# A change to a kernel

A Trainium2 kernel in raw Bass. Each change is traced through the code before it is run; then its result is given, and at the end why.

## The inputs

From the reference program:

~~~python
D_MODEL = 1024
BATCH = 1
SEQ = 256
DEPTH = 2
CHUNK = 64
N_MIXERS = 2
N_GLA_LAYERS = (DEPTH + 1) // 2
N_LRU_LAYERS = DEPTH // 2
EPS = 1e-6
GLA_HEADS = 4
GLA_DK = D_MODEL // 2 // GLA_HEADS
GLA_DV = D_MODEL // GLA_HEADS
GLA_QK = GLA_HEADS * GLA_DK
GLA_VD = GLA_HEADS * GLA_DV
GLA_GATE_RANK = 16
GLA_GATE_TAU = 16.0
GLA_IN = 2 * GLA_QK + 2 * GLA_VD + GLA_GATE_RANK
LRU_WIDTH = D_MODEL
LRU_BLOCKS = 4
LRU_BLOCK_W = LRU_WIDTH // LRU_BLOCKS
CONV_W = 4
LRU_C = 8.0
N_EXPERTS = 16
N_GROUPS = 4
EXPERTS_PER_GROUP = N_EXPERTS // N_GROUPS
TOP_K = 2
D_EXPERT = 512
DEPTH_2 = 1
GRID_W = 64
CTX_LEN = 256
CONV_W_2 = 3
M_HEADS = 4
M_HEAD_DIM = 128
M_WIDTH = M_HEADS * M_HEAD_DIM
M_CHUNK = 64
A_HEADS = 4
A_SUB_DIM = 64
A_V_DIM = 2 * A_SUB_DIM
A_WIDTH = A_HEADS * A_V_DIM
Q_BLOCK = 128
ROPE_BASE = 10000.0
ROPE_FREQS = A_SUB_DIM // 4
S_HEADS = 8
S_HEAD_DIM = 64
S_WIDTH = S_HEADS * S_HEAD_DIM
S_GROUPS = 2
S_STATE = 128
S_CHUNK = 64
D_FF = 2816
N_BRANCH = 3
N_MOD = 6
def setup_inputs(seed=0):
    out = dict(first_inputs(seed))
    for name, value in second_inputs(seed + 1).items():
        if name != "x":
            out[name + "_2"] = value
    return out
def setup_inputs(seed=0):
    import zlib
    import numpy as np
    out = dict(_drawn_inputs(seed))
    spreads = {}
    factors = {'lru_b_r': 8.0,
     'lru_b_i': 8.0,
     'norm1_g_2': 3.977,
     'norm2_g_2': 3.55,
     'm_conv_b_2': 64.0,
     'm_igate_b_2': 48.711,
     'm_norm_g_2': 8.0,
     'a_qnorm_g_2': 8.0,
     'a_knorm_g_2': 8.0,
     'a_lambda_2': 8.0,
     'a_subln_g_2': 8.0,
     's_conv_b_2': 8.0,
     's_d_2': 64.0,
     's_norm_g_2': 6.748}
    for name, (base, spread) in spreads.items():
        noise = np.random.default_rng([zlib.crc32(name.encode()), seed]).standard_normal(out[name].shape)
        drawn = base * np.exp(spread * noise) if base else spread * noise
        out[name] = __import__('jax').numpy.asarray(drawn.astype(out[name].dtype))
    for name, factor in factors.items():
        out[name] = (out[name] * factor).astype(out[name].dtype)
    return out
~~~

## The kernel

This version passes the check below. Parts that the changes do not touch are left out, as marked.

~~~python
import math
from contextlib import ExitStack
import numpy as np
import concourse.bass as bass
from concourse import mybir
F32 = mybir.dt.float32
F32R = mybir.dt.float32r
ALU = mybir.AluOpType
ACT = mybir.ActivationFunctionType
AX = mybir.AxisListType.X
P = 128
D = 1024
KT = D // P
T = 256
TT = T // P
TC = 512
EPS = 1e-6
EXPERTS, GROUPS, D_EXPERT = 16, 4, 512
# ... lines 19 to 28 left out
TILES = 5
FEW = 64
SPAN = 4 * P + FEW
def tiles_of(rank):
    return (0, 1) if rank == 0 else (rank + 1,)
def tiles_until(turn):
# ... lines 35 to 40 stand in the diff
    _in = halves("gate", 0, _i) + (halves("down", 3, _i - 1) if _i else []) + halves("up", 0, _i)
    _few = halves("gate", 3, _i) + halves("up", 3, _i)
    MOE_ORDER += _in + halves("down", 0, _i) + _few
    USED += _in + _few + halves("down", 0, _i)
# ... lines 45 to 49 left out
NTH = {key: n for n, key in enumerate(MOE_SPLIT)}
AT = {key: n for n, key in enumerate(MOE_ORDER)}
USED += MOE_ORDER[len(USED):]
USED_AT = {key: n for n, key in enumerate(USED)}
MOD_CHUNKS = 12
RING = 6
# ... lines 56 to 64 left out
SLOT = 2048
C_ID, C_ONE, C_SGN, C_EPS, C_IOTA, C_TRI, C_RANGE, C_SLOT, C_BLK, C_ROT, C_COS, C_SIN, C_FWD, C_BWD, C_END = np.cumsum(
    [0, 128, 128, 1, 1, 4, 16, 4, 5, 128, 128, 256, 256, 128, 128]).tolist()
def constants():
# ... lines 69 to 71 left out
    half = np.arange(P) // SUB
# ... lines 73 to 93 left out
    c[:, C_SLOT:C_SLOT + TILES] = 1 + s[:, None] + P * np.arange(TILES)[None, :]
# ... lines 95 to 109 left out
        self.at = {}
    def __call__(self, sem, by=1):
        self.at[sem.name] = self.at.get(sem.name, 0) + by
# ... lines 113 to 115 left out
class Banks:
    def __init__(self, banks, ready, taken):
        self.banks, self.ready, self.taken, self.n = banks, ready, taken, 0
    def fill(self, pe, ahead=0):
        n = self.n + ahead
        if n >= len(self.banks):
            pe.wait_ge(self.taken, n - len(self.banks) + 1)
        return self.banks[n % len(self.banks)]
    def read(self, eng):
        eng.wait_ge(self.ready, self.n + 1)
        return self.banks[self.n % len(self.banks)]
    def step(self):
        self.n += 1
def build(nc, A, out):
# ... lines 130 to 137 left out
    def plan():
# ... lines 139 to 178 left out
        for j, chunk in enumerate(WITH_HEADS):
# ... lines 180 to 185 left out
        for half in range(2):
# ... lines 187 to 197 left out
    OUT = [g for g, (what, _) in enumerate(SLOTS) if what in ("gla_out", "lru_out")]
    IN_SPLIT = [g for g, (what, _) in enumerate(SLOTS) if what == "gla_in"] + [g for i, g in enumerate(OUT) if i % 4]
    IN_NTH = {g: n for n, g in enumerate(IN_SPLIT)}
    IN_BY_TOKEN = IN_SPLIT[4:8]
    in_high_used = {}
    MOE_AT = [next(i for i, (what, arg) in enumerate(SLOTS) if what == "moe" and arg[0] == layer) for layer in range(2)]
    SPLIT = [g for g, (what, _) in enumerate(SLOTS) if what == "u"][:12]
    SPLIT_NTH = {g: n for n, g in enumerate(SPLIT)}
    BY_TOKEN = SPLIT[4:8]
    freed, high_used = {}, {}
    with ExitStack() as ctx:
        def sb(name, shape):
            return ctx.enter_context(nc.sbuf_tensor(name, shape, F32))
        sems = {}
        def sem(name):
            if name not in sems:
                sems[name] = ctx.enter_context(nc.semaphore(name))
            return sems[name]
        with nc.sbuf_tensor("ring_low", [P, RING, SLOT], F32R) as ring_low:
# ... lines 217 to 221 left out
        with nc.sbuf_tensor("hh_low", [P, KT, TC], F32R) as hh_low:
# ... lines 223 to 230 left out
        with nc.sbuf_tensor("inv_rounded", [P, 4, TC], F32R) as inv_rounded:
            pass
        inv = sb("inv", [P, 4, TC])
# ... lines 234 to 239 left out
        bias_f = sb("bias_f", [P, 1])
        decay = sb("decay", [P, 2])
        lam_p = sb("lam_p", [P, 256])
# ... lines 243 to 248 stand in the diff
        FF_PARTS = FF_W + 6 * SLOT
        MOE_PARTS = 6 * SLOT + 2 * KT * 4 * P + TT * SPAN + 4 * D_EXPERT
        with nc.sbuf_tensor("parts", [P, MOE_PARTS], F32R) as parts:
# ... lines 252 to 262 left out
        with nc.sbuf_tensor("work_rounded", [P, ROOM], F32R) as work_rounded:
# ... lines 264 to 266 left out
        def room(*shape, of=None):
            n = int(np.prod(shape))
            a = (work if of is None else of)[:, used[0]:used[0] + n]
            used[0] += n
            assert used[0] <= ROOM, (used, shape)
            if len(shape) == 1:
                return a
            names = "abcd"[:len(shape)]
            return a.rearrange(f"p ({' '.join(names)}) -> p {' '.join(names)}",
                               **{k: v for k, v in zip(names, shape)})
        def again(at=0):
            used[0] = at
# ... lines 279 to 286 left out
        banks = [ctx.enter_context(nc.psum_tensor(f"bank{i}", [P, 512], F32))[:, :] for i in range(8)]
        def act_banks():
            return Banks(banks[:4], sem("act_tile_ready"), sem("act_tile_taken"))
        def dve_banks():
            return Banks(banks[4:], sem("dve_tile_ready"), sem("dve_tile_taken"))
        rows_from = ROOM - 1024 - ROW_TILES * P
        again(rows_from)
        prow = room(ROW_TILES, P)
        again()
# ... lines 296 to 299 left out
        g_s, g_o = room(CHUNKS, GLA_H, GLA_DV), room(8, T)
        g_gam = room(4, CHUNKS)
        x_in, c_in = [g_s[:, 2 * i:2 * i + 2].rearrange("p n h v -> p n (h v)") for i in range(2)]
        gla_high, gla_h = room(4, D, of=work_rounded), room(KT, T, of=work_rounded)
# ... lines 304 to 309 stand in the diff
                                                             room(2), room(8))
        r_a, r_b, r_rank, r_w, r_den, r_comb = room(8, 16), room(8, 16), room(32), room(32), room(2), room(32)
        r_cnt, r_n, r_gt, r_eq, r_place, r_base, r_at, r_slot = (room(16), room(4), room(16), room(16), room(4), room(4),
                                                                 room(8), room(2))
        r_of, r_comb4, r_scale = room(16), room(8), room(TILES * 4)
# ... lines 315 to 321 stand in the diff
        mod_row = room(2, 512)
        again(0)
        l_g, l_xb, l_x, l_r, l_i, l_a, l_m, l_h = (room(8, T), room(8, T + 3), room(8, T), room(8, T), room(8, T),
                                                   room(8, T), room(8, T), room(8, T))
        again(0)
# ... lines 327 to 330 left out
        again(base2)
# ... lines 332 to 337 left out
        again(0)
        hb_low = room(6, TC, of=work_rounded)
        again(x_at)
        hb_low_end = room(8, TC, of=work_rounded)
        again(qm_at)
        odd_high, hb_high = room(2, D, of=work_rounded), room(KT, TC, of=work_rounded)
        even_high = inv_rounded.rearrange("p (b a) t -> p b (a t)", b=2)
        assert used[0] <= upper
        assert upper + 9 * TC <= ROOM - 1024
        z_i, z_f, z_sp, z_e, z_inc, z_ir, z_fs, z_ms, z_one = [room(TC) for _ in range(9)]
        wp_i = m_qm[:, 0].rearrange("p a t -> p (a t)")[:, 0:KT * 64].rearrange("p (k n) -> p k n", k=KT)
        wp_f = m_qm[:, 1].rearrange("p a t -> p (a t)").rearrange("p (k n) -> p k n", k=KT)
        again(upper)
        a_q, a_k, a_v = room(4, T), room(4, TC), room(4, 512)
        assert used[0] <= ROOM - 1024
        again(base2)
        a_t, a_u, a_p0, a_p1, a_pt, a_o = room(TC), room(TC), room(TC), room(TC), room(2, 4, T), room(4, T)
        a_st = cond_t[:, 0:16].rearrange("p (b n) -> p b n", b=2)
        s_pad, _, s_x, s_xt = room(8, 2, 258), room(4, T), room(8, TC), room(4, 512)
# ... lines 357 to 362 left out
        a_p = ((a_two(a_p0), a_two(a_p1)), (a_two(a_u), inv[:, 0:2, T:TC]))
        again(base2)
# ... lines 365 to 370 left out
        again(16000)
        g_acc, g_tmp = room(8, T), room(T)
        again(upper)
        g_th = room(24, T)
        again(upper)
        merged_low = [room(4, T, of=work_rounded)]
        again(upper + 8 * T)
        merged_low.append(room(4, T, of=work_rounded))
        again(FF_PARTS)
        merged_high = room(8, T, of=work_rounded)
        def merged_part(o, k):
            return merged_low[k // 4][:, k % 4, :] if o else merged_high[:, k, :]
        again(FF_PARTS)
# ... lines 384 to 386 left out
        again(6144)
        gla_y_low = room(KT, T, of=work_rounded)
        again(16424)
        lru_y_low = room(KT, T, of=work_rounded)
# ... lines 391 to 437 left out
        def ring_half(n, b, of=ring):
            g = SPLIT[n]
            w = of[:, g % RING, :].rearrange("p (k n) -> p k n", k=KT)
# ... lines 441 to 444 left out
        def halves_of(n, b):
            return high_half(n, b), ring_half(n, b, of=ring_low)
# ... lines 447 to 452 left out
        def in_ring_half(n, b, of=ring):
            g = IN_SPLIT[n]
            w = of[:, g % RING, :].rearrange("p (k n) -> p k n", k=KT)
# ... lines 456 to 461 left out
        def in_halves_of(n, b):
            return in_high_half(n, b), in_ring_half(n, b, of=ring_low)
        block = ctx.enter_context(nc.Block())
        @block.tensor
        def _(pe):
# ... lines 467 to 480 left out
            def linear(what, to, rhs, n, kt=KT, tiles=2, first=False, after={}):
                w = weights(what, kt)
                for m in range(tiles):
# ... lines 484 to 492 left out
            def by_token(what, to, src, tiles):
                w = weights(what, KT)
                for t in range(tiles):
# ... lines 496 to 500 left out
            def split_linear(to, streams):
                n = SPLIT_NTH[slot[0]]
                slot[0] += 1
                for m in range(2):
# ... lines 505 to 508 left out
                    for k in range(KT):
                        if n == 0 and m == 0:
                            pe.wait_ge(sem("hb_low"), k + 1)
                        for i, (a_, b_) in enumerate(PASSES):
# ... lines 513 to 517 left out
            def split_by_token(to):
                n = SPLIT_NTH[slot[0]]
                slot[0] += 1
                for t in range(4):
                    ps = to.fill(pe)
                    for k in range(KT):
# ... lines 524 to 526 left out
                        for i, (a_, b_) in enumerate(PASSES):
# ... lines 528 to 532 left out
            def in_linear(to, h_of):
                n = IN_NTH[slot[0]]
                slot[0] += 1
                for m in range(2):
# ... lines 537 to 539 left out
                    for k in range(KT):
                        for i, (a_, b_) in enumerate(PASSES):
# ... lines 542 to 546 left out
            def in_by_token(to, h_of):
                n = IN_NTH[slot[0]]
                slot[0] += 1
                for t in range(TT):
                    ps = to.fill(pe)
                    for k in range(KT):
# ... lines 553 to 555 left out
                        for i, (a_, b_) in enumerate(PASSES):
# ... lines 557 to 561 left out
            def norm_sum(parts, n, lhs=ones, each=None):
# ... lines 563 to 565 left out
                for k, part in enumerate(parts):
                    if each is not None:
                        pe.wait_ge(each, c(each))
                    ins = pe.matmul(ps[:, 0:n], lhs, part, start=k == 0, stop=k == len(parts) - 1)
# ... lines 570 to 640 left out
            def residual_split(which, j):
                n = IN_NTH[slot[0]]
                slot[0] += 1
                for m in range(2):
# ... lines 645 to 647 left out
                    for k in range(KT):
                        if j == 1 and m == 0 and k % 4 == 0:
                            pe.wait_ge(sem("y_low"), 2 * which + k // 4 + 1)
                        for i, (a_, b_) in enumerate(PASSES):
# ... lines 652 to 661 left out
            for n, (a_, b_) in enumerate(((0, 0), (1, 0), (0, 1))):
# ... lines 663 to 733 left out
            for i, chunk in enumerate(BEFORE_GLA_OUT[1:]):
# ... lines 735 to 741 left out
            def experts(layer):
# ... lines 743 to 806 left out
                def hidden_in(kind, rank, i):
                    for half in range(2):
                        w = split_at((kind, rank, i, half), 4)
                        for b, tile in enumerate(tiles_of(rank)):
                            bank = banks[2 * b + (kind == "up")]
                            if kind == "up" and half == 0 and b == 1 and i:
                                pe.wait_ge(sem("y_few_added"), few0 + i)
                            for j in range(4):
                                k = 4 * half + j
                                for n, (a_, b_) in enumerate(PASSES):
# ... lines 817 to 819 left out
                def few_in(kind, i):
                    bank = banks[2 * (kind == "up")]
# ... lines 822 to 829 left out
                def y_bank(rank, b, half):
                    return banks[4 + 2 * (b if rank == 0 else (rank - 1) % 2) + half]
                def hidden_out(rank, i):
                    for half in range(2):
                        w = split_at(("down", rank, i, half), 2)
                        for b, tile in enumerate(tiles_of(rank)):
# ... lines 836 to 845 left out
                def few_out(i):
                    pe.wait_ge(sem("few_out"), few0 + i + 1)
                    for half in range(2):
                        w = whole_at(("down", 3, i, half), 2)
                        for j in range(2):
                            q = 2 * half + j
                            for n in range(2):
                                ins = pe.matmul(banks[3][64 * n:64 * n + 64, :],
# ... lines 854 to 856 left out
                def turn_hidden(n, rank):
                    for b, _ in enumerate(tiles_of(rank)):
                        pe.wait_ge(sem("he_ready"), tiles0 + tiles_until(n) + b + 1)
                        for q in range(FT):
                            ins = pe.transpose(banks[2 * b + 1][:, q * P:(q + 1) * P],
                                               he_of(b)[:, q // 2, (q % 2) * P:(q % 2 + 1) * P], ident)
                        ins.then_inc(sem("he_turned"), 1)
                def turn_few(i):
                    pe.wait_ge(sem("few_hidden"), few0 + i + 1)
                    for b in range(2):
# ... lines 867 to 882 stand in the diff
                        bank = banks[4 + f] if rank == 2 else banks[2 + f % 2]
                        for m in range(2):
                            k = 2 * f + m
                            to = bank[:, m * T:(m + 1) * T]
# ... lines 887 to 897 stand in the diff
                    ps = to_dve.fill(pe)
                    for tile in range(TILES):
                        for r in ((slice(0, P),) if tile < 4 else (slice(0, 64), slice(64, P))):
                            n = P if tile < 4 else FEW
# ... lines 902 to 927 left out
                    turn_few(i)
                for n in range(4, 12):
                    rank, i = SPLIT_TURNS[n]
                    pe.wait_ge(sem("silu"), tiles0 + tiles_until(n))
# ... lines 932 to 953 stand in the diff
                        freed[slot[0]] = (sem("parts_used"), base + USED_AT[key] + 1)
                    else:
                        freed[slot[0]] = (sem("low_ready"), lows0 + NTH[key] + 1)
                    slot[0] += 1
# ... lines 958 to 981 left out
            for j, chunk in enumerate(WITH_LRU_GATE):
# ... lines 983 to 987 left out
            for i, chunk in enumerate(BEFORE_LRU_OUT):
# ... lines 989 to 1051 left out
            def spread(to, *rows):
                ps = to.fill(pe)
                for i, (tile, n, r) in enumerate(rows):
# ... lines 1055 to 1095 left out
            def a_scores(n):
                hd, t = n // 2, n % 2
                for sub in range(2):
                    rows = slice(SUB * sub, SUB * sub + SUB)
# ... lines 1100 to 1102 left out
                    marks["a_score", 2 * n + sub] = to_act.n
# ... lines 1104 to 1148 left out
            def s_row_bank(step):
                return banks[4 + (s_first + step % 2) % 4]
            def s_out_bank(hd):
                return banks[4 + (s_first + 2 + hd // 2 % 2) % 4]
            marks["s_row_bank"], marks["s_out_bank"] = s_row_bank, s_out_bank
            def s_rows(step):
# ... lines 1155 to 1158 left out
                for i, (hd, d) in enumerate(((step - 1, 1), (step, 0))):
# ... lines 1160 to 1193 left out
            for half in range(2):
                for y in (y_m, y_a, y_s):
# ... lines 1196 to 1200 left out
                    linear("branch", to_dve, lambda k: y[:, k, :], T, kt=4, tiles=4,
# ... lines 1202 to 1210 left out
            for j in range(4):
                w = split("w_out", KT)
                for m in range(2):
                    ps = to_dve.fill(pe)
                    for k in range(KT):
                        if j == 0 and m == 0:
                            pe.wait_ge(sem("merged_low"), k + 1)
                        for i, (a_, b_) in enumerate(PASSES):
# ... lines 1219 to 1226 left out
            for b in range(4):
                pe.matmul(banks[4 + b][:, :], f_zero[:, 0:P], f_zero[:, :], start=True, stop=False,
                          skip_group_check=True)
            marks["ff"] = to_act.n
            def up(what, first=False):
                w = split(what, KT)
                for m in range(2):
                    ps = to_act.fill(pe)
                    for k in range(KT):
                        if first and m == 0:
                            pe.wait_ge(sem("h_split"), k + 1)
                        for i, (a_, b_) in enumerate(PASSES):
# ... lines 1239 to 1242 left out
            def down(i):
                w = split("ff_down", 2)
                pe.wait_ge(sem("ff_hidden"), 2 * i + 2)
                for q in range(2):
                    for m in range(KT):
                        for a_, b_ in PASSES:
                            ins = pe.matmul(banks[4 + m // 2][:, (m % 2) * T:(m % 2 + 1) * T],
# ... lines 1250 to 1272 left out
        def _(sp):
# ... lines 1274 to 1281 left out
            for g, (what, arg) in enumerate(SLOTS):
# ... lines 1283 to 1310 left out
        def _(act):
            c = Count()
            tiles = act_banks()
# ... lines 1314 to 1316 left out
            def take(dst, src=None, func=ACT.Identity, n=T, parts=P, done=None, **kw):
                ps = tiles.read(act)
                view = ps[0:parts, 0:n] if src is None else src(ps)
                act.activation(dst, view, func, **kw).then_inc(tiles.taken, 1)
                tiles.step()
                if done is not None:
                    act.wait_ge(tiles.taken, tiles.n)
# ... lines 1324 to 1326 left out
            def inverse(count, n=T, at=0, load=True):
                if load:
                    log_tables()
                ps = tiles.read(act)
                ins = act.activation(lnt[:, 0:n], ps[:, 0:n], ACT.Ln, bias=eps, scale=1.0 / count)
                ins.then_inc(tiles.taken, 1)
                tiles.step()
                act.wait_ge(tiles.taken, tiles.n)
                a(act.activation(inv[:, inv_n[0] % 4, at:at + n], lnt[:, 0:n], ACT.Exp, scale=-0.5), s["norm_inv"])
                inv_n[0] += 1
            def inverses(n, count):
                log_tables()
                first = inv_n[0]
                for i in range(n):
                    ps = tiles.read(act)
                    act.activation(inv[:, (first + i) % 4, 0:T], ps[:, 0:T], ACT.Ln, bias=eps, scale=1.0 / count)                        .then_inc(tiles.taken, 1)
                    tiles.step()
                for i in range(n):
                    act.wait_ge(tiles.taken, tiles.n - n + 1 + i)
                    at = inv[:, (first + i) % 4, 0:T]
# ... lines 1347 to 1353 left out
            def shift_in(shift):
                for k in range(KT):
                    act.wait_ge(sem("h_scaled"), c(sem("h_scaled")))
                    act.activation(hh[:, k, T:TC], hh[:, k, T:TC], ACT.Identity, bias=shift[:, k:k + 1])\
                        .then_inc(sem("h_ready"), 1)
                    c(sem("h_ready"))
            def high_half_in(n, b):
# ... lines 1361 to 1367 left out
                act.activation(high_half(n, b), ring_half(n, b), ACT.Identity).then_inc(sem("half_high"), 1)
            def round_in(dst, shift):
                for k in range(KT):
# ... lines 1371 to 1373 left out
                    act.activation(dst[:, k, :], hh[:, k, T:TC], ACT.Identity, bias=shift[:, k:k + 1])\
                        .then_inc(sem("h_rounded"), 1)
            def in_high_halves(n):
                g = IN_SPLIT[n]
                act.wait_ge(landed[g % RING], 16 * (g // RING + 1))
                for b in range(2):
                    if n >= 2:
                        act.wait_ge(*in_high_used[n - 2, b])
                    act.activation(in_high_half(n, b), in_ring_half(n, b), ACT.Identity).then_inc(sem("in_half_high"), 1)
            residual_in = lambda which: lambda k: (sem("dve_tile_taken"), marks["residual", which, k])
            put_taken = lambda layer: lambda k: (sem("put_taken"), 16 * layer + 12 + k // 2 + 1)
            def out_highs(which, src, ready, chunks=()):
                for half in range(2):
                    act.wait_ge(ready, half + 1)
                    at = slice(4 * half, 4 * half + 4)
                    act.activation(out_part(0, which)[:, at, :], src[:, at, :], ACT.Identity).then_inc(sem("y_high"), 1)
# ... lines 1390 to 1419 left out
            act.activation(low_rank_parts[:, 0], w_lr[:, :, :], ACT.Identity).then_inc(sem("low_rank_high"), 1)
# ... lines 1421 to 1472 left out
            def experts(layer):
# ... lines 1474 to 1479 left out
                marks["scores", layer] = tiles.n
                for i in range(4):
                    t, b = i // 2, i % 2
                    act.wait_ge(sem("dve_tile_ready"), marks["rows", layer, i])
                    act.activation(token_rows[:, 0, t, :, 64 * b:64 * b + 64].rearrange("p j f -> p f j"),
                                   marks["row_bank", layer, i].rearrange("p (f j) -> p f j", j=KT), ACT.Identity)\
# ... lines 1486 to 1490 left out
                def high(kind, rank, i, half):
# ... lines 1492 to 1498 left out
                    act.activation(moe_w[:, n % 3, 0, :], ring[:, g % RING, :], ACT.Identity)\
                        .then_inc(sem("high_ready"), 1)
                def tanh_of(n):
                    rank, i = SPLIT_TURNS[n]
                    act.wait_ge(sem("parts_used"), base + USED_AT["gate", rank, i, 1] + 1)
                    for b, _ in enumerate(tiles_of(rank)):
                        act.activation(th_of(b), two(banks[2 * b]), ACT.Tanh, scale=0.5).then_inc(sem("gate_tanh"), 1)
                def tanh_few(i):
                    act.wait_ge(sem("parts_used"), base + USED_AT["gate", 3, i, 1] + 1)
                    act.activation(th_few, banks[0][:, 0:256], ACT.Tanh, scale=0.5).then_inc(sem("few_tanh"), 1)
                def he_high(n):
                    for b, _ in enumerate(tiles_of(SPLIT_TURNS[n][0])):
                        act.wait_ge(sem("he_turned"), tiles0 + tiles_until(n) + b + 1)
                        act.activation(he_t[:, b, 0, :], banks[2 * b + 1][:, :], ACT.Identity)\
                            .then_inc(sem("he_high"), 1)
                def few_copy(i):
                    act.wait_ge(sem("few_turned"), few0 + i + 1)
                    act.activation(he_few_t, banks[1][:, 0:256], ACT.Identity).then_inc(sem("few_out"), 1)
                def y_copy(rank):
                    act.wait_ge(sem("parts_used"), base + USED_AT["down", rank, 3, 1] + 1)
# ... lines 1519 to 1525 stand in the diff
                        take(xg[:, 0, j, :], n=512)
                    if half == 0:
                        take(x_few, lambda ps: ps.rearrange("p (j c) -> p j c", j=KT))
# ... lines 1529 to 1600 left out
            for k in range(KT):
                act.wait_ge(sem("h_ready"), c.now(sem("h_ready")) - KT + k + 1)
                act.activation(hb_high[:, k, :], hh[:, k, :], ACT.Identity).then_inc(sem("hb_high"), 1)
# ... lines 1604 to 1672 left out
            def a_exps(n):
                for sub in range(2):
                    act.wait_ge(sem("a_max"), 2 * n + sub + 1)
                    take(a_p[n % 2][sub], a_two, func=ACT.Exp, bias=a_st[:, n % 2, 2 + sub:3 + sub], scale=SUB ** -0.5,
                         accum_out=a_st[:, n % 2, 4 + sub:5 + sub])
                marks["a_exp", n] = tiles.n
# ... lines 1679 to 1702 left out
            marks["s_xt"] = tiles.n
# ... lines 1704 to 1712 left out
            for step in range(S_H + 1):
                if step < S_H:
                    s_exps(step + 1)
                    for _ in range(2 if step == 0 else 1):
# ... lines 1717 to 1719 left out
            def high(n):
# ... lines 1721 to 1726 left out
                act.activation(w_parts[:, n % 3, 0, :], ring[:, g % RING, :], ACT.Identity)\
# ... lines 1728 to 1730 left out
            for k in range(KT):
                act.wait_ge(sem("merged"), k + 1)
                act.activation(merged_high[:, k, :], g_acc[:, k, :], ACT.Identity).then_inc(sem("merged_high"), 1)
# ... lines 1734 to 1741 left out
            for k in range(KT):
                act.wait_ge(sem("h_scaled"), c(sem("h_scaled")))
                act.activation(h_parts[:, 0, k, :], hh[:, k, T:TC], ACT.Identity, bias=mods[:, 2, 24 + k:25 + k])\
# ... lines 1745 to 1761 left out
        def _(dve):
            c = Count()
            tiles = dve_banks()
# ... lines 1765 to 1776 left out
            def take():
                return tiles.read(dve)
            def took(ins):
                ins.then_inc(tiles.taken, 1)
                tiles.step()
                dve.wait_ge(tiles.taken, tiles.n)
            inv_n = [0]
            def inverse():
                dve.wait_ge(s["norm_inv"], inv_n[0] + 1)
                i = inv[:, inv_n[0] % 4, :]
                inv_n[0] += 1
                return i
            mul, add, sub, mx = ALU.mult, ALU.add, ALU.subtract, ALU.max
# ... lines 1790 to 1827 left out
            def in_low_halves(n):
                for b in range(2):
                    dve.wait_ge(sem("in_half_high"), 2 * n + b + 1)
                    dve.tensor_tensor(in_ring_half(n, b, of=ring_low), in_ring_half(n, b),
                                      in_high_half(n, b).bitcast(F32), sub).then_inc(sem("in_half_low"), 1)
            def out_lows(which, src):
                for half in range(2):
                    dve.wait_ge(sem("y_high"), 2 * which + half + 1)
                    at = slice(4 * half, 4 * half + 4)
                    dve.tensor_tensor(out_part(1, which)[:, at, :], src[:, at, :], out_part(0, which)[:, at, :].bitcast(F32), sub)\
                        .then_inc(sem("y_low"), 1)
                for n in range(2):
                    in_low_halves(12 + 3 * which + n)
            def low_in(high, shift, before):
                for k in range(KT):
                    dve.wait_ge(sem("h_rounded"), before + k + 1)
                    dve.scalar_tensor_tensor(out=hh_low[:, k, T:TC], in0=hh[:, k, T:TC], scalar=shift[:, k:k + 1],
                                             in1=high[:, k, :].bitcast(F32), op0=add, op1=sub)\
# ... lines 1846 to 1855 left out
            tt(low_rank_parts[:, 1], w_lr[:, :, :], low_rank_parts[:, 0].bitcast(F32), sub, done=sem("low_rank_parts"))
# ... lines 1857 to 1870 left out
            tt(g_z, g_z, g_l, sub)
# ... lines 1872 to 1878 left out
            for j in range(4):
                lc = g_l[:, j, :].rearrange("p (n t) -> p n t", n=CHUNKS)
                tt(lc, lc, g_gam[:, j, :].unsqueeze(2).to_broadcast([P, CHUNKS, 64]), sub,
# ... lines 1882 to 1945 left out
            def experts(layer):
# ... lines 1947 to 1966 left out
                def rows_low(i):
# ... lines 1968 to 1971 left out
                    ins = dve.tensor_tensor(token_rows[:, 1, t, :, at].rearrange("p j f -> p f j"),
                                            ps.rearrange("p (f j) -> p f j", j=KT),
                                            token_rows[:, 0, t, :, at].rearrange("p j f -> p f j").bitcast(F32), sub)
# ... lines 1975 to 1992 left out
                of = r_of.rearrange("p (r g) -> p r g", r=4)
                tt(of, r_place.unsqueeze(1).to_broadcast([P, 4, 4]), steps.unsqueeze(2).to_broadcast([P, 4, 4]),
                   ALU.is_equal)
                tt(of, of, steps.unsqueeze(1).to_broadcast([P, 4, 4]), mul)
                v(dve.tensor_reduce(r_eq[:, 0:4], of, AX, add))
# ... lines 1998 to 2030 left out
                def low(kind, rank, i, half):
# ... lines 2032 to 2034 left out
                    dve.tensor_tensor(moe_w[:, n % 3, 1, :], ring[:, (MOE_AT[layer] + AT[key]) % RING, :],
                                      moe_w[:, n % 3, 0, :].bitcast(F32), sub).then_inc(sem("low_ready"), 1)
                def silu(n):
                    for b, _ in enumerate(tiles_of(SPLIT_TURNS[n][0])):
                        dve.wait_ge(sem("gate_tanh"), tiles0 + tiles_until(n) + b + 1)
                        dve.scalar_tensor_tensor(out=th_of(b), in0=th_of(b), scalar=1.0, in1=two(banks[2 * b]),
                                                 op0=add, op1=mul).then_inc(sem("silu"), 1)
                def hidden(n):
                    rank, i = SPLIT_TURNS[n]
                    dve.wait_ge(sem("parts_used"), base + USED_AT["up", rank, i, 1] + 1)
                    for b, tile in enumerate(tiles_of(rank)):
                        at = 4 * tile + i
                        dve.wait_ge(sem("silu"), tiles0 + tiles_until(n) + b + 1)
                        dve.scalar_tensor_tensor(out=he_of(b), in0=th_of(b), scalar=r_scale[:, at:at + 1],
                                                 in1=two(banks[2 * b + 1]), op0=mul, op1=mul)\
                            .then_inc(sem("he_ready"), 1)
                def he_low(n):
                    for b, _ in enumerate(tiles_of(SPLIT_TURNS[n][0])):
                        dve.wait_ge(sem("he_high"), tiles0 + tiles_until(n) + b + 1)
                        dve.tensor_tensor(he_t[:, b, 1, :], banks[2 * b + 1][:, :], he_t[:, b, 0, :].bitcast(F32),
                                          sub).then_inc(sem("he_split"), 1)
                def silu_few(i):
                    dve.wait_ge(sem("few_tanh"), few0 + i + 1)
                    stt(th_few, th_few, 1.0, banks[0][:, 0:256], add, mul)
                def hidden_few(i):
                    dve.wait_ge(sem("parts_used"), base + USED_AT["up", 3, i, 1] + 1)
                    dve.scalar_tensor_tensor(out=he_few, in0=th_few, scalar=r_scale[:, 16 + i:17 + i],
                                             in1=banks[2][:, 0:256], op0=mul, op1=mul).then_inc(sem("few_hidden"), 1)
                def y_few_add(i):
                    dve.wait_ge(sem("parts_used"), base + USED_AT["down", 3, i, 1] + 1)
                    if i == 0:
                        v(dve.tensor_copy(y_few, banks[3][:, :]), sem("y_few_added"))
# ... lines 2067 to 2074 stand in the diff
                            k = 2 * f + m
                            bank = banks[4 + f] if rank == 2 else banks[2 + f % 2]
                            stt(x[:, k, :], bank[:, m * T:(m + 1) * T], mods[:, layer, 40 + k:41 + k],
                                x[:, k, :], mul, add, done=sem("put_taken") if m else s["dve_step"])
                def places():
                    ps = take()
# ... lines 2081 to 2087 stand in the diff
                    took(ins)
                    dve.sem_inc(sem("put_ready"), 1)
                for half in range(2):
                    for j in range(4 * half, 4 * half + 4):
# ... lines 2092 to 2094 left out
                for n in range(12):
                    rank, i = SPLIT_TURNS[n]
                    if n:
                        low("gate", rank, i, 0)
# ... lines 2099 to 2104 stand in the diff
                    if n == 0:
                        places()
                    if n == 0 and layer == 1:
# ... lines 2108 to 2119 stand in the diff
                        hidden(n)
                        silu_few(i)
                        he_low(n)
                        hidden_few(i)
                    else:
                        if n > 4:
                            low("down", *SPLIT_TURNS[n - 1], 0)
                            low("down", *SPLIT_TURNS[n - 1], 1)
                        hidden(n)
# ... lines 2129 to 2135 stand in the diff
            v(dve.memset(l_xb[:, :, 0:3], 0.0))
            lam8, z8 = col("lru_lambda", 0, 8), misc[:, 8:16]
            ts(misc[:, 24:32], col("lru_b_r", 0, 8), 0.5, None, mul)
            ts(misc[:, 32:40], col("lru_b_i", 0, 8), 0.5, None, mul)
# ... lines 2140 to 2208 left out
            def low_halves(n):
                for b in range(2):
                    dve.wait_ge(sem("half_high"), 2 * n + b + 1)
                    dve.tensor_tensor(ring_half(n, b, of=ring_low), ring_half(n, b), high_half(n, b).bitcast(F32), sub)\
# ... lines 2213 to 2216 left out
            for k in range(KT):
                dve.wait_ge(sem("hb_high"), k + 1)
                dve.tensor_tensor(hb_part(1, k), hh[:, k, :].rearrange("p (s t) -> p s t", s=2),
                                  hb_part(0, k).bitcast(F32), sub).then_inc(sem("hb_low"), 1)
# ... lines 2221 to 2246 left out
            tt(row_r[0:64, :], z_e[0:64, T:TC], z_f[0:64, T:TC], sub)
            v(dve.tensor_copy(row_r[64:P, :], z_e[64:P, T:TC]))
            v(dve.tensor_copy(row_m[0:64, :], z_f[0:64, T:TC]))
            tt(z_inc[0:64, :], z_i[0:64, :], z_e[0:64, :], sub)
# ... lines 2251 to 2373 left out
            tt(misc[:, 44:45], misc[:, 43:44], misc[:, 42:43], sub)
            ts(misc[:, 44:45], misc[:, 44:45], -LAM_INIT, None, add)
            def a_most(n):
                for sub_ in range(2):
                    m = 2 * n + sub_
                    dve.wait_ge(sem("act_tile_ready"), marks["a_score", m])
                    v(dve.tensor_reduce(a_st[:, n % 2, sub_:sub_ + 1], banks[(marks["a_score", m] - 1) % 4][:, :], AX, mx))
# ... lines 2381 to 2431 left out
            def s_least(step):
                for i, (hd, d) in enumerate(((step - 1, 1), (step, 0))):
# ... lines 2434 to 2478 left out
            def low(n):
# ... lines 2480 to 2482 left out
                dve.tensor_tensor(w_parts[:, n % 3, 1, :], ring[:, (ff0 + n) % RING, :],
                                  w_parts[:, n % 3, 0, :].bitcast(F32), sub).then_inc(sem("low_ready"), 1)
            def low_of_merged(k):
                dve.wait_ge(sem("merged_high"), k + 1)
                dve.tensor_tensor(merged_part(1, k), g_acc[:, k, :], merged_part(0, k).bitcast(F32), sub)\
# ... lines 2488 to 2519 left out
            for k in range(KT):
                dve.wait_ge(sem("h_high"), k + 1)
                dve.scalar_tensor_tensor(out=h_parts[:, 1, k, :], in0=hh[:, k, T:TC], scalar=mods[:, 2, 24 + k:25 + k],
                                         in1=h_parts[:, 0, k, :].bitcast(F32), op0=add, op1=sub)\
                    .then_inc(sem("h_split"), 1)
            low(6)
            for i in range(FF_PAIRS):
# ... lines 2527 to 2535 left out
                for q in range(2):
# ... lines 2537 to 2542 left out
                    tt(f_parts[:, 1, i % 2, q, :], f_he[:, i % 2, q, :], f_parts[:, 0, i % 2, q, :].bitcast(F32), sub,
                       done=sem("ff_hidden"))
                low(SPLIT_AT[i][2])
            for k in range(KT):
                if k % 2 == 0:
                    dve.wait_ge(sem("ff_done"), k // 2 + 1)
                stt(x[:, k, :], banks[4 + k // 2][:, (k % 2) * T:(k % 2 + 1) * T], mods[:, 2, 40 + k:41 + k],
# ... lines 2550 to 2556 left out
        'w_branch_m_2', 'w_branch_a_2', 'w_branch_s_2', 'w_out_2', 'w_up_2', 'ffn_conv_w_2', 'w_down_2']
def kernel(**inputs):
    import numpy as _np
# ... lines 2560 to 2566 stand in the diff
        a = _np.ascontiguousarray(inputs[name])
        arrays[f"in_{name}_dram"] = a
        args[name] = nc.dram_tensor(f"in_{name}_dram", a.shape, _mybir.dt.from_np(a.dtype), kind="ExternalInput").ap()
    out = nc.dram_tensor("out_0_dram", (1, T, D), F32, kind="ExternalOutput").ap()
# ... lines 2571 to 2573 left out
~~~

## The check

Each version is built for the chip and then run in the instruction-level simulator with its race detector on. The run must end, and the outputs must be finite and agree with the reference within bounds. A version can fail by a data race, a semaphore race, a deadlock, NaN or inf, wrong values, a read of memory that it has not written, or a refusal by the build. The simulator fills memory that was never written with NaN and refuses most reads of bytes that still belong to an earlier tile.

## Change 1, to the kernel above

~~~diff
--- before.py
+++ after.py
@@ -35,6 +35,7 @@
     return min(turn, 4) * 2 + max(turn - 4, 0)
 def halves(kind, rank, i):
     return [(kind, rank, i, 0), (kind, rank, i, 1)]
+SCATTERED = {5: 0, 6: 3, 9: 1}
 SPLIT_TURNS = [(0, i) for i in range(4)] + [(1, i) for i in range(4)] + [(2, i) for i in range(4)]
 MOE_ORDER, USED = [], []
 for _i in range(4):
@@ -243,6 +244,7 @@
         d_skip = sb("d_skip", [P, 4])
         misc = sb("misc", [P, 64])
         order = ctx.enter_context(nc.sbuf_tensor("order", [P, 4], mybir.dt.int32))
+        y_low = ctx.enter_context(nc.sbuf_tensor("y_low", [P, 2, 2, 512], F32R))
         ROOM = 28440
         PARTS = (2 * KT + 2 * FT) * T + 4 * SLOT
         FF_W = 6912
@@ -304,6 +306,8 @@
         low_rank_parts = room(2, KT, 16, of=work_rounded)
         assert used[0] <= rows_from
         again(MOE_PARTS)
+        put_rounded = room(TILES, T, of=work_rounded)
+        again(MOE_PARTS)
         put = room(TILES, T)
         numbers = put.rearrange("p a t -> p (a t)")[:, 0:SPAN]
         r_s, r_sel, r_pair, r_gs, r_gm, r_key, r_km, r_oh = (room(32), room(32), room(8, 6), room(8), room(2), room(8),
@@ -315,7 +319,7 @@
         th_of = lambda i: hh[:, 2 * i:2 * i + 2, T:TC]
         he_of = lambda i: hh[:, 4 + 2 * i:6 + 2 * i, T:TC]
         two = lambda ps: ps.rearrange("p (a n) -> p a n", a=2)
-        y_sb = inv.rearrange("p (i h) n -> p i h n", i=2)
+        y_high = inv_rounded.rearrange("p (i h) n -> p i h n", i=2)
         x_few, y_few, th_few, he_few, he_few_t = room(KT, FEW), room(512), room(256), room(256), room(256)
         assert used[0] <= ROOM - 1024
         again(ROOM - 1024)
@@ -867,16 +871,16 @@
                         ins = pe.transpose(banks[1][:, b * P:(b + 1) * P], he_few[:, b * P:(b + 1) * P], ident)
                     ins.then_inc(sem("few_turned"), 1)
                 PUT_AT = {0: 0, 3: 1, 1: 2, 2: 3}
-                def scatter(rank):
+                def scatter(rank, *fs):
                     tiles = tiles_of(rank)
                     if rank == 3:
                         pe.wait_ge(sem("y_few_added"), few0 + 4)
                     else:
-                        pe.wait_ge(sem("y_copied"), 8 * layer + 4 + 2 * rank)
+                        pe.wait_ge(sem("y_split"), 8 * layer + 4 + 2 * rank)
                     if rank == 0:
                         pe.wait_ge(sem("put_ready"), layer + 1)
                         pe.wait_ge(sem("y_few_added"), few0 + 4)
-                    for f in range(4):
+                    for f in fs:
                         n = 16 * layer + 4 * PUT_AT[rank] + f
                         if n >= 2 and rank != 2:
                             pe.wait_ge(sem("put_taken"), n - 1)
@@ -887,11 +891,12 @@
                             at = slice((k % 4) * P, (k % 4 + 1) * P)
                             if rank == 3:
                                 r = slice(64 * (k // 4), 64 * (k // 4) + 64)
-                                ins = pe.matmul(to, y_few[r, at], put[r, 4, :], start=True, stop=True)
+                                ins = pe.matmul(to, y_few[r, at], put_rounded[r, 4, :].bitcast(F32), start=True, stop=True)
                             else:
                                 for b, tile in enumerate(tiles):
-                                    ins = pe.matmul(to, y_sb[:, b, k // 4, at], put[:, tile, :],
-                                                    start=b == 0, stop=b == len(tiles) - 1)
+                                    for o, part in enumerate((y_high, y_low)):
+                                        ins = pe.matmul(to, part[:, b, k // 4, at], put_rounded[:, tile, :],
+                                                        start=b == 0 and o == 0, stop=b == len(tiles) - 1 and o == 1)
                         ins.then_inc(sem("put_out"), 1)
                 def places():
                     pe.wait_ge(sem("combine"), layer + 1)
@@ -932,22 +937,20 @@
                     hidden_in("gate", rank, i)
                     if n == 4:
                         few_out(3)
-                    if n == 5:
-                        scatter(0)
-                    if n == 6:
-                        scatter(3)
-                    if n == 9:
-                        scatter(1)
+                    if n in SCATTERED:
+                        scatter(SCATTERED[n], 0, 1)
                     pe.wait_ge(sem("he_split"), tiles0 + tiles_until(n))
                     hidden_in("up", rank, i)
                     if n == 5:
-                        pe.wait_ge(sem("y_copied"), 8 * layer + 4)
+                        pe.wait_ge(sem("y_split"), 8 * layer + 4)
                     if n > 4:
                         hidden_out(*SPLIT_TURNS[n - 1])
                     turn_hidden(n, rank)
+                    if n in SCATTERED:
+                        scatter(SCATTERED[n], 2, 3)
                 pe.wait_ge(sem("he_split"), tiles0 + 16)
                 hidden_out(2, 3)
-                scatter(2)
+                scatter(2, 0, 1, 2, 3)
                 for n, key in enumerate(MOE_ORDER):
                     assert SLOTS[slot[0]] == ("moe", (layer, *key))
                     if key[1] == 3:
@@ -1519,7 +1522,7 @@
                     for b, _ in enumerate(tiles_of(rank)):
                         for half in range(2):
                             at = 4 + 2 * (b if rank == 0 else (rank - 1) % 2) + half
-                            act.activation(y_sb[:, b, half, :], banks[at][:, :], ACT.Identity)\
+                            act.activation(y_high[:, b, half, :], banks[at][:, :], ACT.Identity)\
                                 .then_inc(sem("y_copied"), 1)
                 for half in range(2):
                     for j in range(4 * half, 4 * half + 4):
@@ -2067,8 +2070,17 @@
                     else:
                         tt(y_few, y_few, banks[3][:, :], add, done=sem("y_few_added"))
                 PUT_AT = {0: 0, 3: 1, 1: 2, 2: 3}
-                def put_in(rank):
-                    for f in range(4):
+                def y_lows(rank):
+                    n = 8 * layer + (0, 4, 6)[rank]
+                    for b, _ in enumerate(tiles_of(rank)):
+                        for half in range(2):
+                            n += 1
+                            at = 4 + 2 * (b if rank == 0 else (rank - 1) % 2) + half
+                            dve.wait_ge(sem("y_copied"), n)
+                            dve.tensor_tensor(y_low[:, b, half, :], banks[at][:, :],
+                                              y_high[:, b, half, :].bitcast(F32), sub).then_inc(sem("y_split"), 1)
+                def put_in(rank, *fs):
+                    for f in fs:
                         n = 16 * layer + 4 * PUT_AT[rank] + f + 1
                         dve.wait_ge(sem("put_out"), n)
                         for m in range(2):
@@ -2081,7 +2093,7 @@
                     took(dve.tensor_scalar(r_scale, ps[:, 0:4 * TILES], 0.5, None, mul))
                     ps = take()
                     for tile in range(TILES):
-                        ins = dve.tensor_scalar(put[:, tile, :], ps[:, 0:T],
+                        ins = dve.tensor_scalar(put_rounded[:, tile, :], ps[:, 0:T],
                                                 con[:, C_SLOT + tile:C_SLOT + tile + 1], None, ALU.is_equal)
                         if tile < TILES - 1:
                             v(ins)
@@ -2099,6 +2111,10 @@
                         low("gate", rank, i, 1)
                     if n > 4:
                         he_low(n - 1)
+                    if n == 4:
+                        y_lows(0)
+                    if n == 9:
+                        y_lows(1)
                     low("up", rank, i, 0)
                     low("up", rank, i, 1)
                     silu(n)
@@ -2108,12 +2124,10 @@
                         context_in()
                     if 0 < n < 5:
                         y_few_add(n - 1)
-                    if n == 5:
-                        put_in(0)
-                    if n == 6:
-                        put_in(3)
-                    if n == 9:
-                        put_in(1)
+                    if n in SCATTERED:
+                        put_in(SCATTERED[n], 0, 1)
+                    if n - 1 in SCATTERED:
+                        put_in(SCATTERED[n - 1], 2, 3)
                     if n < 4:
                         low("down", 0, i, 0)
                         low("down", 0, i, 1)
@@ -2129,7 +2143,8 @@
                 low("down", 2, 3, 0)
                 low("down", 2, 3, 1)
                 he_low(11)
-                put_in(2)
+                y_lows(2)
+                put_in(2, 0, 1, 2, 3)
             experts(0)
             gain(2, 1, 8, col("norm_mix_g", 8, 8))
             norm(gains[:, 2, :])
@@ -2560,7 +2575,7 @@
     import concourse.bacc as _bacc
     from concourse import mybir as _mybir
     from concourse.bass_utils import run_bass_kernel_spmd as _run
-    nc = _bacc.Bacc("TRN2", target_bir_lowering=False, num_devices=1)
+    nc = _bacc.Bacc("TRN2", target_bir_lowering=False, num_devices=1, dynamic_dma_scratch_size=2048)
     arrays, args = {}, {}
     inputs = dict(inputs, consts=constants())
     for name in _INS + ["consts"]:
~~~

### Trace

1. The diff, hunk by hunk.
 - `SCATTERED = {5: 0, 6: 3, 9: 1}`: a table from turn to rank.
 - `y_low`: a new SBUF tensor [P, 2, 2, 512] F32R, 2048 words, 8192 bytes per partition.
 - `put_rounded`: [5, 256] of `work_rounded` at MOE_PARTS, the offset of `put`.
 - `y_high`: a view of `inv_rounded`, in place of `y_sb`, a view of `inv`.
 - PE `scatter(rank, *fs)`: waits on `y_split` instead of `y_copied` and runs only the f given. Rank 3 multiplies `y_few` by `put_rounded` bitcast to F32. Other ranks run a high and a low matmul per tile.
 - PE turn loop: f 0 and 1 run after the gate, f 2 and 3 after `turn_hidden`. The wait before `hidden_out` at n == 5 moves to `y_split`. Rank 2 runs all four f at the end.
 - ACT `y_copy` writes `y_high`.
 - DVE: a new `y_lows(rank)` writes `y_low` and increments `y_split`; `put_in(rank, *fs)`; `places` writes `put_rounded`.
 - DVE turn loop: `y_lows(0)` at n 4, `y_lows(1)` at n 9, and `put_in` in halves. The tail runs `y_lows(2)` and all of `put_in(2)`.
 - `dynamic_dma_scratch_size=2048` on the builder.

2. Space. Growth is 8192 bytes per partition. The Trainium skill's SBUF page puts the DMA-descriptor scratch at 16 KiB out of 224 KiB. The new argument reads as 2 KiB of scratch, which would give back 14 KiB, more than the growth. The full tensor list is partly left out, so no total can be formed. The printed lines show nothing that overflows.

3. Operands. `matmul(to, part[:, b, k // 4, at], put_rounded[:, tile, :])` takes F32R on both sides, each [P,128] or [P,256]. ACT writes `y_high` and DVE writes `y_low`, both declared F32R. `places` fills all five tiles of `put_rounded` before `sem_inc(put_ready)`, and the first scatter waits `put_ready >= layer + 1`. In rank 3 both operands are F32. Every new operand has a writer before its read.

4. Accumulation flags. Rank 0 has tiles (0, 1): the start is at b=0,o=0 and the stop at b=1,o=1. Rank 1 has tile (2,): start at o=0, stop at o=1. The two m share a bank in disjoint columns, and the m=0 group is closed before m=1 starts. The flags fit.

5. Counts of `y_split`. `y_lows(0)` waits `y_copied` 8L+1..4 and raises `y_split` to 8L+4. `y_lows(1)` starts from 8L+4 and ends at 8L+6; `y_lows(2)` ends at 8L+8. The PE waits 8L + 4 + 2*rank, that is 4, 6 and 8. These agree.

6. Can `y_copy(1)` overwrite `y_high[:, 0]` while `scatter(0, 2, 3)` still reads it? It waits `parts_used` for ("down", 1, 3, 1). The PE issues that matmul at n=8, after the second half of scatter 0 at n=5, and matmuls complete in program order. The same chain covers `y_low`, since `y_lows(1)` waits for `y_copied`. Banks 4 and 5 are rewritten by `hidden_out(1, 0)` at n=5 only after `y_split >= 8L+4`, which follows the DVE reads. No race there.

7. Can DVE's `y_lows(0)` at n=4 block? It needs `y_copy(0)` on ACT, which needs `down, 0, 3, 1`, and DVE's part of that was issued at n=3. Where ACT calls `y_copy(0)` is left out, so this stays undecided.

8. Does the pair `put_out` / `put_taken` still meet after the halves were split? The PE raises `put_out` once per f. DVE raises `put_taken` once per f, at m=1 (`done=sem("put_taken") if m else s["dve_step"]`). Layer 0, n=5:
 - PE: gate, then `scatter(0, 0, 1)`. f=0 has n=0 and f=1 has n=1, so neither waits. `put_out` reaches 2.
 - DVE: `put_in(0, 0, 1)` waits `put_out` 1 and 2; `put_taken` reaches 2. `n - 1 = 4` is not in SCATTERED. Then the down lows and `hidden(5)`.
 - PE: up, `hidden_out(1, 0)`, `turn_hidden(5)`, then `scatter(0, 2, 3)`. f=2 waits `put_taken >= 1` and f=3 waits `>= 2`; both pass. `put_out` reaches 4.

9. n=6. The PE runs the gate and then `scatter(3, 0, 1)`. Since `PUT_AT[3] = 1`, f=0 has n = 4 and `pe.wait_ge(sem("put_taken"), n - 1)` asks for `put_taken >= 3`. It holds 2. The third increment comes from `put_in(0, 2, 3)`.

10. DVE at n=6: the gate lows, `he_low(5)`, the up lows, `silu(6)`, then in printed order:
 - `if n in SCATTERED: put_in(SCATTERED[n], 0, 1)`, which is `put_in(3, 0, 1)`. Its first wait is `put_out >= 16*0 + 4*1 + 0 + 1 = 5`.
 - Only after it, `if n - 1 in SCATTERED: put_in(SCATTERED[n - 1], 2, 3)`, which is `put_in(0, 2, 3)`.
 `put_out` is 4, and the fifth increment belongs to the scatter matmul that the PE holds back. The PE needs `put_taken` 3 from DVE's later call, and DVE needs `put_out` 5 from the PE's later matmul. That is a cycle.

11. Might something else break it? Another increment of `put_taken` would disturb ACT's own formula `16 * layer + 12 + k // 2 + 1`, which counts exactly 16 per layer. Likewise `put_in` counts `put_out` at 16 per layer. DVE may even stop earlier, at `silu(6)`: it needs `gate_tanh` of turn 6, and that gate was issued before the PE's wait, so `silu(6)` proceeds to the blocked line. Both queues wait in order, so neither can pass its own wait. The old code ran all of `put_in(0)` at n=5, which supplied `put_taken` 4 before rank 3 began.

12. The remaining pair: at n=7 only `put_in(3, 2, 3)` would run, and at n=10 only `put_in(1, 2, 3)`. Turns 5 and 6 are the only adjacent keys, so the collision occurs only there, once per layer.

13. Weighing. The races and counts in steps 3 to 6 close, while steps 2 and 7 rest partly on unprinted lines. The cycle of steps 9 and 10 depends on no timing: with `put_taken` at 2 and `put_out` at 4, PE and DVE would stop in turn 6 of the first expert layer. The forecast is a deadlock.

Verdict before the run: it deadlocks (chance of passing: 3 in 100).

### Result

The version deadlocked.

~~~text
DeadlockException: Deadlock detected!
simulate(): machine quiescent with 24 timeline(s) still parked — deadlock:
  Core 0: DVE waits for PE, PE waits for DVE.
  Core 0: DVE is stuck at I-13860 (TensorScalarPtr, kernel.py:1779): put_out (Sem153) is 4 and must be >= 5. PE I-2582 (Matmult, kernel.py:894) would add 1, but comes 1 instruction after I-2581, where PE is stuck; 27 more instructions would add to it.
  Core 0: PE is stuck at I-2581 (Matmult, kernel.py:894): put_taken (Sem154) is 2 and must be >= 3. DVE I-13862 (TensorScalarPtr, kernel.py:1779) would add 1, but comes 1 instruction after I-13860, where DVE is stuck; 29 more instructions would add to it.
  Core 0: PL is stuck at I-16921
~~~

## Trying a fix

Steps 9 and 10 found it: PE waits for `put_taken` (Sem154) 3 against 2, DVE for `put_out` (Sem153) 5 against 4. DVE must drain rank 0's second half before rank 3's first; swapping the calls keeps the scatters split. Turns 5 and 6 alone collide.

~~~diff
--- before.py
+++ after.py
@@ -2125,8 +2125,8 @@
                     if 0 < n < 5:
                         y_few_add(n - 1)
+                    if n - 1 in SCATTERED:
+                        put_in(SCATTERED[n - 1], 2, 3)
                     if n in SCATTERED:
                         put_in(SCATTERED[n], 0, 1)
-                    if n - 1 in SCATTERED:
-                        put_in(SCATTERED[n - 1], 2, 3)
                     if n < 4:
                         low("down", 0, i, 0)
~~~

At turn 6 `put_in(0, 2, 3)` needs `put_out` 3 and 4, both present, and raises `put_taken` to 4. That admits both matmul groups of `scatter(3, 0, 1)`, which supply 5 and 6. Counts then stay in step through turn 10. No space or semaphore is added. The run already passed `y_lows(0)` in layer 0; the unprinted place of `y_copy(1)` on ACT could still hide a second deadlock, and the later values are untested. Chance of passing: 88 in 100.

The patched version passed the check.

The pass confirms that putting `put_in(SCATTERED[n - 1], 2, 3)` before `put_in(SCATTERED[n], 0, 1)` cures the cycle, and that no second deadlock follows, the guessed risk at the unprinted `y_copy(1)` included. The two scatter halves, the split of y and the scratch argument stay, and no wait is added, so nothing of the change is given up. The patched version was not run on a chip.

## Why change 1 failed

The deciding rule comes from the code: when a producer waits for the consumer's running count, the consumer must not wait for a part that the producer can issue only after the consumer has taken one which stands later in its own order. Before the change all of `put_in(0)` stood in turn 5, ahead of any part of rank 3, so the order held.

A chip would hang too (not run): the Trainium skill's page on debugging hangs names unsatisfiable semaphore waits as a cause, and its PSUM page gives VectorE a strict FIFO queue and matmuls program order.

The trace in hindsight. The forecast of a deadlock was right. Step 10 decided it, on the counts of steps 8 and 9.

Step 9 is false in "The third increment comes from `put_in(0, 2, 3)`", and step 10 repeats it with "from DVE's later call". In DVE's printed order the next increment of `put_taken` is f = 0, m = 1 of `put_in(3, 0, 1)`, the I-13862 of the message. It is blocked just the same, so the cycle stands.

Steps 2 and 7 rested on left-out lines. The failing run got past the build and into turn 6, which settles space and the reachability of `y_lows(0)` in layer 0; the patched version's pass settles it for layer 1 as well. The trace named no second fault, and the pass shows none. The closures of steps 3 to 6 agree with the patched version, in the simulator only.

To carry over. When one engine's calls are split and a part is postponed by a turn, list both engines' calls in issue order for adjacent turns, and check with the semaphore counts that no call waits for a part of the next group which the other engine can issue only after a leftover part that is consumed later.
